# A change to a kernel

A Trainium2 kernel in Tile. Each change is traced through the code before it is run; then its result is given, and at the end why.

## The inputs

From the reference program:

~~~python
D_MODEL = 1024
BATCH = 1
SEQ = 256
DEPTH = 2
GRID_W = 64
CTX_LEN = 256
N_MIXERS = 2
N_ATT_LAYERS = (DEPTH + 1) // 2
N_SSM_LAYERS = DEPTH // 2
ATT_HEADS = 16
ATT_KV_HEADS = 4
HEAD_DIM = 64
ATT_GROUP = ATT_HEADS // ATT_KV_HEADS
ATT_DIM = ATT_HEADS * HEAD_DIM
ATT_IN_DIM = ATT_DIM + 2 * ATT_KV_HEADS * HEAD_DIM
WINDOW = 128
BLOCK = 128
SPAN = BLOCK + 2 * WINDOW
ROPE_BASE = 10000.0
ROPE_AXIS_DIM = HEAD_DIM // 2
SSM_D_INNER = 2 * D_MODEL
SSM_HEAD_DIM = 64
SSM_HEADS = SSM_D_INNER // SSM_HEAD_DIM
SSM_GROUPS = 4
SSM_GROUP_HEADS = SSM_HEADS // SSM_GROUPS
SSM_STATE = 128
SSM_CONV_W = 5
SSM_CHUNK = 128
SSM_CONV_DIM = SSM_D_INNER + 2 * SSM_GROUPS * SSM_STATE
SSM_IN_DIM = SSM_D_INNER + SSM_CONV_DIM + 2 * SSM_HEADS
SSM_NORM_GROUPS = SSM_GROUPS
FF_DIM = 4 * D_MODEL
N_MOD = 6
ALPHA = (2.0 * DEPTH) ** 0.25
BETA = (8.0 * DEPTH) ** -0.25
LN_EPS = 1e-5
RMS_EPS = 1e-5
NEG_INF = -1e30
kernel_name = 'hybrid_swa_ssd_flow_backbone'
def setup_inputs(seed: int = 0) -> dict:
    key = jax.random.key(seed)
    ks = jax.random.split(key, 24)
    f = jnp.float32
    d = D_MODEL
    def nrm(k, shape, scale):
        return jax.random.normal(k, shape, f) * scale
    dt0 = jnp.exp(jax.random.uniform(ks[15], (N_SSM_LAYERS, 2, SSM_HEADS), f, math.log(1e-3), math.log(1e-1)))
    return {
        'x': nrm(ks[0], (BATCH, SEQ, d), 1.0),
        'c': nrm(ks[1], (BATCH, d), 1.0),
        'ctx': nrm(ks[2], (BATCH, CTX_LEN, d), 1.0),
        'c_ctx': nrm(ks[3], (d,), 1.0),
        'w_mod': nrm(ks[4], (DEPTH, d, N_MOD * d), 0.5 * d ** -0.5),
        'b_mod': nrm(ks[5], (DEPTH, N_MOD * d), 0.02),
        'ln_mix_g': 1.0 + nrm(ks[6], (DEPTH, d), 0.02),
        'ln_mix_b': nrm(ks[7], (DEPTH, d), 0.02),
        'ln_ff_g': 1.0 + nrm(ks[8], (DEPTH, d), 0.02),
        'ln_ff_b': nrm(ks[9], (DEPTH, d), 0.02),
        'att_w_in': nrm(ks[10], (N_ATT_LAYERS, d, ATT_IN_DIM), d ** -0.5),
        'att_w_out': nrm(ks[11], (N_ATT_LAYERS, ATT_DIM, d), BETA * ATT_DIM ** -0.5),
        'att_sink': nrm(ks[12], (N_ATT_LAYERS, ATT_HEADS), 0.5),
        'ssm_w_in': nrm(ks[13], (N_SSM_LAYERS, d, SSM_IN_DIM), d ** -0.5),
        'ssm_conv_w': nrm(ks[14], (N_SSM_LAYERS, SSM_CONV_W, SSM_CONV_DIM), SSM_CONV_W ** -0.5),
        'ssm_conv_b': nrm(ks[16], (N_SSM_LAYERS, SSM_CONV_DIM), 0.02),
        'ssm_dt_bias': dt0 + jnp.log(-jnp.expm1(-dt0)),
        'ssm_a_log': jnp.log(jax.random.uniform(ks[17], (N_SSM_LAYERS, 2, SSM_HEADS), f, 1.0, 16.0)),
        'ssm_d': 1.0 + nrm(ks[18], (N_SSM_LAYERS, SSM_HEADS), 0.1),
        'ssm_norm_g': 1.0 + nrm(ks[19], (N_SSM_LAYERS, SSM_D_INNER), 0.02),
        'ssm_w_out': nrm(ks[20], (N_SSM_LAYERS, SSM_D_INNER, d), BETA * SSM_D_INNER ** -0.5),
        'ff_w1': nrm(ks[21], (DEPTH, d, FF_DIM), d ** -0.5),
        'ff_w2': nrm(ks[22], (DEPTH, FF_DIM, d), BETA * FF_DIM ** -0.5),
    }
def setup_inputs(seed=0):
    import zlib
    import numpy as np
    out = dict(_drawn_inputs(seed))
    spreads = {}
    factors = {'ctx': 5.478,
     'b_mod': 3.136,
     'att_sink': 64.0,
     'ssm_conv_b': 8.0,
     'ssm_d': 8.0,
     'ssm_norm_g': 36.208}
    for name, (base, spread) in spreads.items():
        noise = np.random.default_rng([zlib.crc32(name.encode()), seed]).standard_normal(out[name].shape)
        drawn = base * np.exp(spread * noise) if base else spread * noise
        out[name] = __import__('jax').numpy.asarray(drawn.astype(out[name].dtype))
    for name, factor in factors.items():
        out[name] = (out[name] * factor).astype(out[name].dtype)
    return out
~~~

## The kernel

This version passes the check below. Parts that the changes do not touch are left out, as marked.

~~~python
from contextlib import ExitStack
import numpy as np
import concourse.bass as bass
import concourse.tile as tile
from concourse import mybir
F32 = mybir.dt.float32
F32R = mybir.dt.float32r
BF16 = mybir.dt.bfloat16
AF = mybir.ActivationFunctionType
ALU = mybir.AluOpType
AX = mybir.AxisListType
PSUM = bass.MemoryType.PSUM
DRAM = bass.MemoryType.DRAM
ALPHA = 4.0 ** 0.25
EPS = 1e-5
LAG = 3
VEC = {}
_o = 0
for _n, _w in (("bmod", 96), ("mixg", 16), ("mixb", 16), ("ffg", 16), ("ffb", 16), ("convw", 120),
               ("convb", 24), ("normg", 16), ("dskip", 16), ("dtb", 1), ("alog", 1), ("sink", 16), ("c", 16)):
    VEC[_n] = (_o, _o + _w)
    _o += _w
NVEC = _o
CON = {}
# ... lines 25 to 28 left out
NCON = _o
NU = 102
NZ = 6
class Net:
    def __init__(self, tc, aps):
        self.tc, self.nc, self.a = tc, tc.nc, aps
        self.raw, self.wready, self.wpos, self.wout = None, {}, 0, 0
    def emit_w(self, n, halves=None):
        nc = self.nc
        half = n % 2
        if half == 0:
            self.raw = self.wraw.tile([128, 2048], F32, tag="raw", name=f"raw{n}")
# ... lines 41 to 43 left out
        if halves is None:
            wh = self.wsp.tile([128, 1024], F32R, tag="wh", name=f"wh{n}")
            wl = self.wsp.tile([128, 1024], F32R, tag="wl", name=f"wl{n}")
            self.wready[n] = (wh, wl)
            halves = [(wh[:, 0:512], wl[:, 0:512]), (wh[:, 512:1024], wl[:, 512:1024])]
        for q, (h, l) in enumerate(halves):
            c = slice(512 * q, 512 * q + 512)
            nc.scalar.copy(h, src[:, c])
            nc.vector.tensor_sub(l, src[:, c], h.bitcast(F32))
    def next_w(self, ahead=2):
        n = self.wout
        self.wout += 1
        while self.wpos < min(2 * NU, n + 1 + ahead):
            self.emit_w(self.wpos)
            self.wpos += 1
        wh, wl = self.wready.pop(n)
        return wh.rearrange("p (k c) -> p k c", c=128), wl.rearrange("p (k c) -> p k c", c=128)
    def gemm(self, ps, w, ah, al, c0, c1, ks=range(8)):
        mm = self.nc.tensor.matmul
        wh, wl = w
        for k in ks:
            mm(ps, wh[:, k, :], ah[k][:, c0:c1], start=(k == 0), stop=False)
            mm(ps, wh[:, k, :], al[k][:, c0:c1], start=False, stop=False)
            mm(ps, wl[:, k, :], ah[k][:, c0:c1], start=False, stop=(k == 7))
    def bank(self, tag, name, shape=(128, 512)):
        return self.ps.tile(list(shape), F32, tag=tag, name=name, bufs=dict(mm=4, aux=3, md=1)[tag])
    def vec(self, n):
        return self.vecs[:, VEC[n][0]:VEC[n][1]]
    def mods_mm(self, ps, k, wm):
        n = wm.shape[1] // 4
        for j in range(4):
            self.nc.tensor.matmul(ps[32 * j:32 * j + 32, 0:n], self.cs[:, k, :], wm[:, j * n:(j + 1) * n],
                                  start=(k == 0), stop=(k == 7))
    def mods_out(self, i, ps, n, cuts):
        nc = self.nc
        m4 = self.tmp.tile([128, 256], F32, tag="t1", name="m4")[:, :n]
        nc.scalar.copy(m4, ps[:, 0:n])
        q = n // 128
        pt = ps[:, 256:512]
        for c in range(q):
            nc.tensor.transpose(pt[:, c * 128:(c + 1) * 128], m4[:, c * 128:(c + 1) * 128], self.ident)
        ptv = pt[:, :n].rearrange("p (c j r) -> p j c r", c=q, j=4)
        for j0, w, t in cuts:
            bm = self.vec("bmod")[:, i * 48 + t:i * 48 + t + w]
            for v in range(2):
                nc.vector.tensor_tensor(self.mT[i][:, v, t:t + w].rearrange("p (j c) -> p j c", c=q),
                                        ptv[:, j0:j0 + w // q, :, v], bm.rearrange("p (j c) -> p j c", c=q),
                                        op=ALU.add)
            if 8 <= t < 16 or t == 32:
                nc.vector.tensor_scalar(self.mT[i][:, :, t:t + w], self.mT[i][:, :, t:t + w], 1.0, None, op0=ALU.add)
    def mods_load(self, i, b, k):
        wm = self.wm.tile([128, 1024], F32, tag="wm", name=f"wm{i}{b}{k}")
        self.nc.sync.dma_start(wm, self.a["w_mod"][i, b, :, k, :])
        return wm
    def mods(self, i, b, loaded=()):
        ps = self.bank("md", f"mod{i}{b}")
        for k in range(8):
            wm = loaded[k] if k < len(loaded) else self.mods_load(i, b, k)
            self.mods_mm(ps, k, wm)
            yield
        self.mods_out(i, ps, 256, [(0, 8, 8 * b)])
        yield
    def run(self, gen):
        for _ in gen:
            pass
    def affine(self, name, gv, bv, streams, scale, shift):
        nc = self.nc
        t = self.cst.tile([128, 6, 8], F32, name=name)
        for s in streams:
            nc.gpsimd.tensor_mul(t[:, 2 * s, :], gv, scale[:, s, :])
            nc.gpsimd.tensor_mul(t[:, 2 * s + 1, :], bv, scale[:, s, :])
            nc.gpsimd.tensor_add(t[:, 2 * s + 1, :], t[:, 2 * s + 1, :], shift[:, s, :])
        nc.gpsimd.tensor_scalar(t[:, 4, :], gv, ALPHA, 0.0, op0=ALU.mult, op1=ALU.add)
        nc.gpsimd.tensor_scalar(t[:, 5, :], bv, ALPHA, 0.0, op0=ALU.mult, op1=ALU.add)
        return t
    def split_u(self, s, k, src, sc, sh, uh, ul):
        nc = self.nc
        c = slice(256 * s, 256 * s + 256)
        nc.scalar.activation(uh[k][:, c], src, AF.Identity, bias=sh, scale=sc)
        t = self.tmp.tile([128, 256], F32, tag="t1", name="ut")
        nc.vector.tensor_scalar(t, src, sc, sh, op0=ALU.mult, op1=ALU.add)
        nc.vector.tensor_sub(ul[k][:, c], t, uh[k][:, c].bitcast(F32))
    def new_act(self, nm, n=8):
        return ([self.act.tile([128, 512], F32R, tag="ah", name=f"{nm}h{k}") for k in range(n)],
                [self.act.tile([128, 512], F32R, tag="al", name=f"{nm}l{k}") for k in range(n)])
    def pilot(self, s, bank):
        nc = self.nc
        p = bank[:, 256:512]
        for m in range(4):
            nc.tensor.matmul(p[32 * m:32 * m + 32, :], self.ones, self.X[s][:, m, :], start=True, stop=True)
        sm = self.tmp.tile([128, 256], F32, tag="t1", name="pil")
        nc.scalar.activation(sm, p, AF.Copy, scale=2.0)
        nc.tensor.matmul(p, self.avg, sm, start=True, stop=True)
        for h in range(4):
            x = self.X[s][:, 2 * h:2 * h + 2, :]
            nc.vector.tensor_tensor(x, x, p.unsqueeze(1).broadcast_to([128, 2, 256]), op=ALU.subtract)
    def stats(self, s, bank, m, n):
        nc = self.nc
        x = self.X[s][:, m:m + n, :]
        sq = self.t2.tile([128, 2, 256], F32, tag="t2", name=f"sq{m}")[:, :n, :]
        nc.scalar.activation(sq, x, AF.Square)
        for v, src in ((0, x), (64, sq)):
            for i in range(n):
                j = v + 32 * ((m + i) % 2)
                nc.tensor.matmul(bank[j:j + 32, 0:256], self.ones, src[:, i, :], start=(m + i < 2), stop=(m + i >= 6))
    def colsum(self, ps, src, ms):
        for m in ms:
            j = 32 * (m % 4)
            self.nc.tensor.matmul(ps[j:j + 32, :256], self.ones, src[:, m - ms[0], :], start=(m < 4), stop=(m >= 4))
    def spread(self, ps, nm):
        nc = self.nc
        sm = self.tmp.tile([128, 256], F32, tag="t1", name=f"{nm}s")
        nc.scalar.copy(sm, ps[:, :256])
        b = self.bank("aux", f"{nm}b")
        nc.tensor.matmul(b[:, :256], self.avg, sm, start=True, stop=True)
        return b[:, :256]
    def rstd(self, ps, nm, scale, eps):
        nc = self.nc
        sm = self.tmp.tile([128, 256], F32, tag="t1", name=f"{nm}s")
# ... lines 163 to 166 left out
        r = self.tmp.tile([128, 2], F32, tag="r2", name=f"{nm}r")
        nc.scalar.activation(r, t[:, 0:2], AF.Sqrt, bias=eps, scale=scale)
        nc.vector.reciprocal(r, r)
        d = self.tmp.tile([128, 256], F32, tag="t1", name=f"{nm}d")
# ... lines 171 to 176 left out
    def ln_ahead(self, s, nm, bank, X):
        nc = self.nc
        sm = self.tmp.tile([128, 256], F32, tag="t1", name=f"{nm}s")
# ... lines 180 to 185 left out
        r = self.tmp.tile([128, 2], F32, tag="r2", name=f"{nm}r")
# ... lines 187 to 190 left out
        d = self.tmp.tile([128, 256], F32, tag="t1", name=f"{nm}d")
# ... lines 192 to 202 left out
    def ln_joint(self, s, nm, mps, X):
        nc = self.nc
        mu = self.spread(mps, nm + "m")
        vps = self.bank("aux", f"{nm}v")
        for q in range(4):
            xs = X[:, 2 * q:2 * q + 2, :]
            nc.vector.tensor_tensor(xs, xs, mu.unsqueeze(1).broadcast_to([128, 2, 256]), op=ALU.subtract)
            sq = self.t2.tile([128, 2, 256], F32, tag="t2", name=f"{nm}q")
            nc.scalar.activation(sq, xs, AF.Square)
            self.colsum(vps, sq, range(2 * q, 2 * q + 2))
        return self.rstd(vps, nm + "w", 1.0, self.eps)
    def ln(self, s, nm, bank, aff, uh, ul, X, out=None, ahead=False):
        nc = self.nc
        rs = (self.ln_ahead if ahead else self.ln_joint)(s, nm, bank, X)
        for q in range(4):
            xs = X[:, 2 * q:2 * q + 2, :]
            nc.vector.tensor_tensor(xs, xs, rs.unsqueeze(1).broadcast_to([128, 2, 256]), op=ALU.mult)
            for k in (2 * q, 2 * q + 1):
                if out is not None:
                    g, b = (v[:, k:k + 1] for v in aff)
                    if k in (3, 7):
                        nc.vector.tensor_scalar(X[:, k, :], X[:, k, :], g, b, op0=ALU.mult, op1=ALU.add)
                    elif k in (1, 5):
                        nc.gpsimd.tensor_scalar(X[:, k, :], X[:, k, :], g, b, op0=ALU.mult, op1=ALU.add)
                    else:
                        nc.scalar.activation(X[:, k, :], X[:, k, :], AF.Identity, scale=g, bias=b)
                    continue
                self.split_u(s, k, X[:, k, :], aff[:, 2 * s, k:k + 1], aff[:, 2 * s + 1, k:k + 1], uh, ul)
                nc.gpsimd.tensor_scalar(X[:, k, :], X[:, k, :], aff[:, 4, k:k + 1], aff[:, 5, k:k + 1],
                                        op0=ALU.mult, op1=ALU.add)
            if out is not None:
                nc.sync.dma_start(out[:, 2 * q:2 * q + 2, :], xs)
    def proj(self, nm, ah, al, g, streams, lag, sums, off=0):
        nc = self.nc
        ws = {}
        for t in range(8 + (lag if len(streams) > 1 else 0)):
            for s in streams[::-1]:
                m = t - (lag if s == 1 else 0)
                if not 0 <= m < 8:
                    continue
                if m not in ws:
                    ws[m] = self.next_w()
                ps = self.bank("mm", f"{nm}{s}{m}")[:, :256]
                self.gemm(ps, ws[m], ah, al, 256 * s + off, 256 * s + off + 256)
                x = self.X[s][:, m, :]
                nc.vector.scalar_tensor_tensor(x, ps, g[:, s, m:m + 1], x, op0=ALU.mult, op1=ALU.add)
                if sums is not None and len(streams) > 1:
                    if m % 4 == 3:
                        if m == 3:
                            sums[s] = self.bank("aux", f"{nm}sum{s}")
                        self.colsum(sums[s], self.X[s][:, m - 3:m + 1, :], range(m - 3, m + 1))
                elif sums is not None:
                    if m == 3:
                        sums[s] = self.bank("aux", f"{nm}sum{s}")
                        self.pilot(s, sums[s])
                        self.stats(s, sums[s], 0, 2)
                        self.stats(s, sums[s], 2, 2)
                    elif m == 5:
                        self.stats(s, sums[s], 4, 2)
                    elif m > 5:
                        self.stats(s, sums[s], m, 1)
                yield s, m
    def proj_joint(self, nm, ah, al, g):
        nc = self.nc
        for m in range(8):
            w = self.next_w()
            ps = self.bank("mm", f"{nm}{m}")
            self.gemm(ps, w, ah, al, 0, 512)
            for s in range(2):
                x = self.X[s][:, m, :]
                nc.vector.scalar_tensor_tensor(x, ps[:, 256 * s:256 * s + 256], g[:, s, m:m + 1], x,
                                               op0=ALU.mult, op1=ALU.add)
            yield m
    def hidden(self, ps, c0, c1, fh, fl):
        nc = self.nc
        n = c1 - c0
        r = self.fp.tile(list(fh.shape), F32, tag="r", name="r")
        nc.scalar.activation(r[:, :n], ps, AF.Relu)
        nc.scalar.activation(fh[:, c0:c1], r[:, :n], AF.Square)
        q = self.fp.tile(list(fh.shape), F32, tag="q", name="q")
        nc.vector.tensor_mul(q[:, :n], r[:, :n], r[:, :n])
        nc.vector.tensor_sub(fl[:, c0:c1], q[:, :n], fh[:, c0:c1].bitcast(F32))
    def ff(self, nm, uh, ul, g, streams, sums, mid=None):
        joint = len(streams) > 1
        for c in range(4):
            fs = {}
            def hid(m, ss):
                if m not in fs:
                    fs[m] = (self.next_w(),
                             self.fp.tile([128, 256 * len(streams)], F32R, tag="fh", name=f"{nm}fh{m}"),
                             self.fp.tile([128, 256 * len(streams)], F32R, tag="fl", name=f"{nm}fl{m}"))
                w, fh, fl = fs[m]
                c0, c1 = 256 * ss[0], 256 * ss[-1] + 256
                ps = self.bank("mm", f"{nm}a{m}")[:, :c1 - c0]
                self.gemm(ps, w, uh, ul, c0, c1)
                self.hidden(ps, c0, c1, fh, fl)
            if joint and c == 0:
                for t in range(8 + LAG):
                    if t >= LAG:
                        hid(t - LAG, [1])
                    if t < 8:
                        hid(t, [0])
                    yield
            else:
                for m in range(8):
                    hid(m, streams)
                    yield
            fh = [fs[m][1] for m in range(8)]
            fl = [fs[m][2] for m in range(8)]
            if c < 3 and joint:
                for m in self.proj_joint(f"{nm}b{c}", fh, fl, g):
                    yield
            else:
                for s, m in self.proj(f"{nm}b{c}", fh, fl, g, streams, LAG, sums if c == 3 else None):
                    if c == 3 and m == 7 and mid is not None:
                        mid(s)
                    yield
    def rope(self, dst, src):
        nc = self.nc
        t = self.aq.tile([128, 256], F32, tag="rt", name="rt", bufs=1)
        nc.vector.tensor_mul(dst, src, self.cos)
        nc.vector.stream_shuffle(t, src, [(i + 16) % 32 for i in range(32)])
        nc.vector.tensor_mul(t, t, self.sin)
        nc.vector.tensor_add(dst, dst, t)
    def kdup(self, hi, lo, g, src):
        nc = self.nc
        a = g % 2
        for b in (a, 1 - a):
            nc.scalar.copy(hi[64 * b:64 * b + 64, g, :], src)
        for b in range(2):
            nc.vector.tensor_sub(lo[64 * b:64 * b + 64, g, :], src, hi[64 * a:64 * a + 64, g, :].bitcast(F32))
    def qsplit(self, e, o, src):
        nc = self.nc
        nc.scalar.copy(e[0:64], src[0:64])
        nc.scalar.copy(o[64:128], src[64:128])
        nc.vector.tensor_sub(e[64:128], src[0:64], e[0:64].bitcast(F32))
        nc.vector.tensor_sub(o[0:64], src[64:128], o[64:128].bitcast(F32))
    def scores(self, p, t, q):
# ... lines 341 to 344 left out
        P = [self.ap.tile([128, 512], F32, tag="P", name=f"P{p}{t}{a}", bufs=4) for a in range(2)]
        T = 1 if t < 2 else 2
        mx = self.ap.tile([128, 2, 8], F32, tag="st", name=f"st{p}{t}")
# ... lines 348 to 387 left out
    def mix(self, p, t, P):
        nc = self.nc
        g = p // 2
        PT = [self.ap.tile([128, 512], F32, tag="PT", name=f"PT{p}{t}{a}", bufs=3) for a in range(2)]
        for a in range(2):
            pt = self.bank("aux", f"pt{p}{t}{a}")
            for c in range(4):
                o = c if t < 2 else 2 * (c % 2) + c // 2
                nc.tensor.transpose(pt[:, o * 128:o * 128 + 128], P[a][:, c * 128:c * 128 + 128], self.ident)
            nc.scalar.copy(PT[a], pt)
        n, keys = (128, range(4)) if t < 2 else (256, range(2, 4))
        po = self.bank("aux", f"o{p}{t}")[:, :n]
        for i, kt in enumerate(keys):
            for a in range(2):
                nc.tensor.matmul(po[64 * a:64 * a + 64, :], self.V[:, kt, g * 64:g * 64 + 64],
                                 PT[a][:, i * n:i * n + n], start=(i == 0), stop=(i == len(keys) - 1))
        c = slice(t * 128, t * 128 + n)
        nc.scalar.copy(self.oh[p][:, c], po)
        nc.vector.tensor_sub(self.ol[p][:, c], po, self.oh[p][:, c].bitcast(F32))
    def kv_tiles(self):
        nc = self.nc
        self.krh = self.ap1.tile([128, 4, 256], F32R, name="krh")
        self.krl = self.ap1.tile([128, 4, 256], F32R, name="krl")
        self.kph = self.ap1.tile([128, 4, 256], F32R, name="kph")
        self.kpl = self.ap1.tile([128, 4, 256], F32R, name="kpl")
        self.V = self.ap1.tile([128, 4, 256], F32, name="V")
        self.sink8 = self.ap1.tile([128, 16], F32, name="sink8")
    def v_gemm(self, banks, vs, uh, ul, ks):
        mm = self.nc.tensor.matmul
        for i in range(2):
            for k in ks:
                wh, wl = (w[:, 256 * (k % 2):256 * (k % 2) + 256] for w in vs[k // 2])
                for t in range(2):
                    ps = banks[i][:, 256 * t:256 * t + 256]
                    c = slice((2 * i + t) * 128, (2 * i + t) * 128 + 128)
                    mm(ps, uh[k][:, c], wh, start=(k == 0 and t == 0), stop=False)
                    mm(ps, ul[k][:, c], wh, start=False, stop=False)
                    mm(ps, uh[k][:, c], wl, start=False, stop=(k == 7 and t == 1))
    def kv_start(self, uh, ul):
# ... lines 427 to 443 left out
        for h in range(4):
            if h < 3:
                next(quarter)
            if h < 2:
                next(quarter)
            for t in range(4):
                self.gemm(bs[t], ws[2 * (t % 2) + t // 2], uh, ul, 0, 512, range(2 * h, 2 * h + 2))
# ... lines 451 to 459 left out
    def k_rope(self, ps):
        kr = self.aq.tile([128, 256], F32, tag="kr", name="kr")
        self.rope(kr, ps[:, 0:256])
        return kr
    def k_parts(self, g, ps, kr):
        c = slice(64 * (g % 2), 64 * (g % 2) + 64)
        self.kdup(self.kph, self.kpl, g, ps[c, 256:512])
        self.kdup(self.krh, self.krl, g, kr[c, :])
    def attention(self, uh, ul, filler, k0, kr, k1, q1):
        qs = self.qs
        pend = []
        for p in range(8):
            q = qs.pop(p)
            for t in range(3):
                P = self.scores(p, t, q)
                pend.append((p, t, P))
                if p == 0 and t == 0:
                    qf = self.q_gemm(2, uh, ul, "aux")
# ... lines 478 to 480 left out
                if p == 0 and t == 1:
                    self.k_parts(2, k1, kr)
                    self.k_parts(3, k1, kr)
                for _ in range(2):
                    next(filler, None)
                if len(pend) > 1:
                    self.mix(*pend.pop(0))
                if t == 0 and p < 6:
# ... lines 489 to 493 left out
    def q_gemm(self, p, uh, ul, tag):
        w = self.next_w()
        ps = self.bank(tag, f"q{p}")
        self.gemm(ps, w, uh, ul, 0, 512)
        qf = self.ap.tile([128, 512], F32, tag="qf", name=f"qf{p}", bufs=1)
        self.nc.scalar.copy(qf, ps)
        return qf
    def q_parts(self, p, ps):
        qe = self.aq.tile([128, 512], F32R, tag="qe", name=f"qe{p}", bufs=3)
        qo = self.aq.tile([128, 512], F32R, tag="qo", name=f"qo{p}", bufs=3)
        re = self.aq.tile([128, 256], F32R, tag="re", name=f"re{p}", bufs=3)
        ro = self.aq.tile([128, 256], F32R, tag="ro", name=f"ro{p}", bufs=3)
        self.qsplit(qe, qo, ps)
        qr = self.aq.tile([128, 256], F32, tag="kr", name=f"qr{p}")
        self.rope(qr, ps[:, 0:256])
        self.qsplit(re, ro, qr)
        return qe, qo, re, ro
    def setup(self, ctx):
        tc, nc, a = self.tc, self.nc, self.a
        self.ctx = ctx
        pool = lambda n, b, **k: ctx.enter_context(tc.tile_pool(name=n, bufs=b, **k))
        self.cst = pool("cst", 1)
        self.xp = pool("xp", 1)
        self.act = pool("act", 16)
# ... lines 518 to 520 left out
        self.ps = pool("ps", 4, space=PSUM)
        self.vecs = self.cst.tile([128, NVEC], F32, name="vecs")
        nc.scalar.dma_start(self.vecs, a["vecs"])
        self.con = self.cst.tile([128, 512], F32, name="con")
        self.X = [self.xp.tile([128, 8, 256], F32, name=f"X{s}") for s in range(2)]
# ... lines 526 to 528 left out
        self.cs = self.cst.tile([128, 8, 32], F32, name="cs")
        nc.vector.memset(self.cs, 0.0)
        nc.scalar.activation(self.cs[:, :, 0:2], self.vec("c").rearrange("p (k v) -> p k v", v=2), AF.Silu)
        self.mT = [self.cst.tile([128, 2, 48], F32, name=f"mT{i}") for i in range(2)]
        self.ones = self.cst.tile([128, 32], F32, name="ones")
        nc.vector.memset(self.ones, 1.0)
        self.avg = self.cst.tile([128, 128], F32, name="avg")
        nc.vector.memset(self.avg, 1.0 / (32 * 1024))
        self.sel = self.cst.tile([128, 2], F32, name="sel")
# ... lines 538 to 540 left out
        self.eps = self.cst.tile([128, 1], F32, name="eps")
        nc.vector.memset(self.eps, EPS)
        self.identb = self.cst.tile([128, 128], BF16, name="identb")
        self.maskb = self.cst.tile([128, 256], BF16, name="maskb")
    def layer0(self):
        tc, nc, a = self.tc, self.nc, self.a
        con = self.rot = self.xp.tile([128, 512], F32, name="con0")
        self.cos, self.sin = con[:, 0:256], con[:, 256:512]
        mT = self.mT[0]
        uh, ul = self.new_act("u0")
        def quarters():
            for h in range(4):
                ps = self.bank("md", f"mod0{h}")
                for k in range(0, 8, 2):
                    wm = self.st.tile([128, 2, 512], F32, tag="wm0", name=f"wm0{h}{k}", bufs=4)
                    nc.sync.dma_start(wm, a["w_mod0"][h, :, k:k + 2, :])
                    for kk in range(2):
                        self.mods_mm(ps, k + kk, wm[:, kk, :])
                for s in range(2):
                    nc.sync.dma_start(self.X[s][:, 2 * h:2 * h + 2, :], a["xT"][s, :, 2 * h:2 * h + 2, :])
                if h == 2:
                    mask = self.st.tile([128, 256], F32, tag="mask", name="mask", bufs=1)
                    nc.sync.dma_start(self.con[:, 128:], a["con"][:, 128:512])
                    nc.sync.dma_start(con, a["con"][:, 512:1024])
                    nc.sync.dma_start(mask, a["con"][:, 1024:])
                    nc.gpsimd.tensor_copy(self.identb, self.ident)
                    nc.gpsimd.tensor_copy(self.maskb, mask)
                yield
                self.mods_out(0, ps, 128, [(0, 2, 2 * h), (2, 2, 8 + 2 * h)])
                for k in range(2 * h, 2 * h + 2):
                    for s in range(2):
                        x = self.X[s][:, k, :]
                        self.split_u(s, k, x, mT[:, s, 8 + k:9 + k], mT[:, s, k:k + 1], uh, ul)
                        nc.gpsimd.tensor_scalar(x, x, ALPHA, 0.0, op0=ALU.mult, op1=ALU.add)
                yield
        self.quarters = quarters()
        nc.scalar.dma_start(self.con[:, 0:128], a["con"][:, 0:128])
        oh, ol = self.new_act("o")
        self.oh, self.ol = oh, ol
        filler = self.chain(*[self.mods(0, b) for b in range(2, 6)], *[self.mods(1, b) for b in range(2)])
        sums = {}
        with tc.tile_pool(name="wm", bufs=2) as self.wm:
            with tc.tile_pool(name="att1", bufs=1) as self.ap1:
                self.kv_tiles()
                with tc.tile_pool(name="attq", bufs=2) as self.aq:
                    with tc.tile_pool(name="st", bufs=2) as self.st:
                        kq = self.kv_start(uh, ul)
                    with tc.tile_pool(name="att", bufs=2) as self.ap:
                        self.attention(uh, ul, filler, *kq)
            u2h, u2l = self.new_act("u1")
            with tc.tile_pool(name="t2", bufs=2) as self.t2:
                self.run(filler)
                warm = self.tmp.tile([128, 2], F32, tag="r2", name="warm")
                nc.scalar.copy(warm[:, 0:1], oh[7][:, 511:512].bitcast(F32))
                nc.scalar.activation(warm[:, 0:1], self.eps, AF.Sqrt)
                for s, m in self.proj("ao", oh, ol, mT[:, :, 16:24], (0, 1), LAG, sums):
                    if m == 7:
                        if s == 0:
                            aff = self.affine("affm0", self.vec("mixg")[:, 0:8], self.vec("mixb")[:, 0:8], (0, 1),
                                              mT[:, :, 32:40], mT[:, :, 24:32])
                        self.ln(s, f"lm0{s}", sums[s], aff, u2h, u2l, self.X[s])
                        if s == 0:
                            self.run(self.mods(1, 2))
        self.zp = self.ctx.enter_context(tc.tile_pool(name="zp", bufs=1))
        with tc.tile_pool(name="fp", bufs=2) as fp, tc.tile_pool(name="t2b", bufs=2) as self.t2, \
                tc.tile_pool(name="wm1", bufs=2) as self.wm:
            self.fp = _Multi(tc, fp, dict(fh=9, fl=9, r=2, q=2))
            self.u3 = None
            state = {}
            def mid(s):
                if "aff" not in state:
                    state["aff"] = self.affine("afff0", self.vec("ffg")[:, 0:8], self.vec("ffb")[:, 0:8], (0, 1),
                                               self.mT[1][:, :, 8:16], self.mT[1][:, :, 0:8])
                    self.u3 = self.new_act("u2")
                self.ln(s, f"lf0{s}", sums[s], state["aff"], self.u3[0], self.u3[1], self.X[s])
                self.run(self.mods(1, 3 + s))
            self.run(self.ff("f0", u2h, u2l, mT[:, :, 40:48], (0, 1), sums, mid))
    def conv(self, ps, ct, n, out):
        nc = self.nc
        y = self.sp.tile([128, 512], F32, tag="cy", name=f"cy{ct}")[:, :256 * n]
        cw = lambda k: self.vec("convw")[:, 24 * k + ct:24 * k + ct + 1]
        nc.scalar.activation(y, ps, AF.Identity, bias=self.vec("convb")[:, ct:ct + 1], scale=cw(2))
        yv = y.rearrange("p (s l) -> p s l", l=256)
        pv = ps.rearrange("p (s l) -> p s l", l=256)
        for k, d in ((0, -2), (1, -1), (3, 1), (4, 2)):
            lo, hi = max(0, -d), 256 - max(0, d)
            o = yv[:, :, lo:hi]
            nc.vector.scalar_tensor_tensor(o, pv[:, :, lo + d:hi + d], cw(k), o, op0=ALU.mult, op1=ALU.add)
        t = self.sp.tile([128, 512], F32, tag="ct", name=f"ct{ct}")[:, :256 * n]
        nc.scalar.activation(t, y, AF.Tanh, scale=0.5)
        for i, o in enumerate(out):
            c = slice(256 * i, 256 * i + 256)
            nc.vector.scalar_tensor_tensor(o, t[:, c], 1.0, y[:, c], op0=ALU.add, op1=ALU.mult)
    def xl(self):
        self.nxl += 1
        return self.X[1][:, self.nxl % 8, :]
    def dt_chain(self, uh, ul):
        nc, tc = self.nc, self.tc
        mm = nc.tensor.matmul
        wr = self.wraw.tile([128, 2048], F32, tag="raw", name="wdt")[:, :512]
        nc.sync.dma_start(wr, self.a["wdt"].rearrange("p k c -> p (k c)"))
        wh = self.wsp.tile([128, 1024], F32R, tag="wh", name="wdth")[:, :512]
        wl = self.wsp.tile([128, 1024], F32R, tag="wl", name="wdtl")[:, :512]
# ... lines 644 to 646 left out
        ps = self.bank("mm", "dt")[:64, :]
# ... lines 648 to 650 left out
        den, one = self.sp.tile([128, 256], F32, tag="xc", name="dden"), self.rot[:, :256]
        for s in range(2):
            nc.vector.tensor_scalar(x[64 * s:64 * s + 64], ps[:, 256 * s:256 * s + 256], self.vec("dtb")[:64], None,
                                    op0=ALU.add)
        st(e, x, -1.0, x, op0=ALU.mult, op1=ALU.max)
        nc.scalar.activation(e, e, AF.Exp, scale=-1.0)
        nc.vector.tensor_scalar(den, e, 2.0, None, op0=ALU.add)
        nc.vector.reciprocal(den, den)
        nc.vector.tensor_mul(e, e, den)
# ... lines 660 to 677 left out
        eQ = self.sp.tile([128, 256], F32, tag="xc", name="deQ")
# ... lines 679 to 687 left out
    def z_tile(self, j, uh, ul):
        nc = self.nc
        w = self.next_w()
        ps = self.bank("mm", f"z{j}")[:, :256]
        self.gemm(ps, w, uh, ul, 0, 256)
        z = self.zp.tile([128, 256], F32, tag="z", name=f"z{j}", bufs=6)
        t = self.rot[:, 256:512]
        nc.scalar.activation(t, ps, AF.Tanh, scale=0.5)
        nc.vector.scalar_tensor_tensor(z, t, 1.0, ps, op0=ALU.add, op1=ALU.mult)
        self.zs[j] = z
    def ssm_in(self, g, uh, ul):
# ... lines 699 to 701 left out
        G = self.G[g] = {}
        B = sp.tile([128, 512], F32, tag="B", name=f"B{g}")
        C = G["C"] = sp.tile([128, 256], F32, tag="C", name=f"C{g}")
        w = self.next_w()
        ps = self.bank("mm", f"B{g}")
# ... lines 707 to 710 left out
        ps = self.bank("mm", f"C{g}")[:, :256]
# ... lines 712 to 715 left out
        G["xt"] = [sp.tile([128, 2, 512], F32, tag=f"xt{d}", name=f"xt{g}{d}") for d in range(2)]
        xw = [sp.tile([128, 2, 512], F32, tag=f"xw{d}", name=f"xw{g}{d}") for d in range(2)]
        Bt = sp.tile([128, 2, 128], F32, tag="Bt", name=f"Bt{g}")
        for j in range(4):
# ... lines 720 to 723 left out
            xc = sp.tile([128, 256], F32, tag="xc", name=f"xc{g}{j}")
# ... lines 725 to 742 left out
            if j == 0:
# ... lines 744 to 746 left out
                cf = G["cb0"] = sp.tile([128, 384], F32, tag="cf", name=f"cf{g}")
                cb = G["cb1"] = sp.tile([128, 384], F32, tag="cb", name=f"cb{g}")
# ... lines 749 to 762 left out
        for d in range(2):
# ... lines 764 to 766 left out
            S = sp.tile([128, 512], F32, tag=f"S{d}", name=f"S{g}{d}")
# ... lines 768 to 770 left out
    def ssd(self, g, yh, yl):
# ... lines 772 to 774 left out
        G = self.G[g]
        ys = []
        rps = self.bank("aux", f"rms{g}")
        for j in range(4):
            M, Cs = [], []
            for d in range(2):
                r = 32 * d + 8 * g + 2 * j
                A = sp.tile([128, 2, 256], F32, tag="A", name=f"A{g}{j}{d}")
                E = sp.tile([128, 2, 256], F32, tag="E", name=f"E{g}{j}{d}")
                nc.sync.dma_start(A, self.dq[0, r:r + 2, :].partition_broadcast(128))
                nc.sync.dma_start(E, self.dq[1, r:r + 2, :].partition_broadcast(128))
                W = sp.tile([128, 2, 384], F32, tag="W", name=f"W{g}{j}{d}")
# ... lines 787 to 810 left out
            sq = self.tmp.tile([128, 256], F32, tag="t1", name="ysq")
# ... lines 812 to 816 left out
        for j in range(4):
# ... lines 818 to 822 left out
            nc.vector.tensor_sub(L, y, H.bitcast(F32))
        yield
    def weave(self, a, b, per=1):
        for _ in a:
            for _ in range(per):
                next(b, None)
        for _ in b:
            pass
    def layer1(self):
        tc, nc, a = self.tc, self.nc, self.a
        uh, ul = self.u3
        mT = self.mT[1]
        yh, yl = self.new_act("y")
        self.zs, self.G, self.nxl = {}, {}, 0
        self.eps4 = self.cst.tile([128, 1], F32, name="eps4")
        nc.vector.memset(self.eps4, 4 * EPS)
        self.dsk = self.cst.tile([128, 16], F32, name="dsk")
        nc.gpsimd.tensor_scalar(self.dsk, self.vec("dskip"), 0.5, 0.0, op0=ALU.mult, op1=ALU.add)
        self.sT = self.cst.tile([128, 2, 192], F32, name="sT")
        self.aneg = self.cst.tile([128, 1], F32, name="aneg")
        nc.scalar.activation(self.aneg, self.vec("alog"), AF.Exp)
        with tc.tile_pool(name="dq", bufs=1, space=DRAM) as dqp:
            dq = dqp.tile([2, 64, 256], F32, name="dq")
            self.dq = dq
            with tc.tile_pool(name="sp", bufs=2) as sp:
# ... lines 848 to 851 left out
                self.dt_chain(uh, ul)
                self.run(self.ssm_in(0, uh, ul))
                for g in range(1, 4):
                    self.weave(self.ssd(g - 1, yh, yl), self.ssm_in(g, uh, ul))
                gm = mT[:, :, 16:24]
                self.weave(self.ssd(3, yh, yl), self.proj("so0", yh, yl, gm, (0,), 0, None))
        aff = self.affine("affm1", self.vec("mixg")[:, 8:16], self.vec("mixb")[:, 8:16], (0,),
                          mT[:, :, 32:40], mT[:, :, 24:32])
        u4h, u4l = self.new_act("u4")
        sums = {}
        with tc.tile_pool(name="t2c", bufs=2) as self.t2, tc.tile_pool(name="wm2", bufs=8) as self.wm, \
                tc.tile_pool(name="fp1", bufs=2) as fp:
            wm = []
            for s, m in self.proj("so1", yh, yl, gm, (0,), 0, sums, off=256):
                wm.append(self.mods_load(1, 5, m))
            self.ln(0, "lm1", sums[0], aff, u4h, u4l, self.X[0], ahead=True)
            self.run(self.mods(1, 5, wm))
            self.fp = _Multi(tc, fp, dict(fh=9, fl=9, r=2, q=2))
            self.run(self.ff("f1", u4h, u4l, mT[:, :, 40:48], (0,), sums))
            self.ln(0, "lf1", sums[0], (self.vec("ffg")[:, 8:16], self.vec("ffb")[:, 8:16]), None, None, self.X[0],
                    out=a["out"], ahead=True)
    def chain(self, *gs):
        for g in gs:
            yield from g
class _Multi:
    def __init__(self, tc, pool, bufs):
        self.pool, self.bufs = pool, bufs
    def tile(self, shape, dt, tag, name):
        return self.pool.tile(shape, dt, tag=tag, name=name, bufs=self.bufs[tag])
def units(w):
    k, n = w.shape
    return w.reshape(8, 128, n // 256, 2, 128).transpose(2, 1, 3, 0, 4).reshape(n // 256, 128, 2048)
def layout(i):
    f = np.float32
    x, ctx = np.asarray(i["x"]), np.asarray(i["ctx"])
    i = {k: np.asarray(v) for k, v in i.items()}
    xT = np.stack([t[0].T.reshape(8, 128, 256).transpose(1, 0, 2) for t in (x, ctx)])
    win = i["att_w_in"][0]
    wv = win[:, 1280:].reshape(8, 128, 256).transpose(1, 0, 2).reshape(1, 128, 2048)
    down = lambda w: [units(w[c * 1024:(c + 1) * 1024]) for c in range(w.shape[0] // 1024)]
    sin = i["ssm_w_in"][0]
    z, xs, B, C = sin[:, :2048], sin[:, 2048:4096], sin[:, 4096:4608], sin[:, 4608:5120]
    ff = lambda l: [w for c in range(4) for w in (units(i["ff_w1"][l][:, c * 1024:(c + 1) * 1024]),
                                                 units(i["ff_w2"][l][c * 1024:(c + 1) * 1024]))]
    tiles = [z[:, :128 * NZ]]
    for g in range(4):
        tiles += [B[:, g * 128:(g + 1) * 128], C[:, g * 128:(g + 1) * 128], xs[:, g * 512:(g + 1) * 512],
                  z[:, max(g * 512, 128 * NZ):(g + 1) * 512]]
    wall = np.concatenate(
        [units(win[:, 1024:1280]), units(win[:, :256]), wv, units(win[:, 256:1024])] + down(i["att_w_out"][0]) + ff(0)
        + [units(np.concatenate(tiles, axis=1))] + down(i["ssm_w_out"][0]) + ff(1))
    col = lambda v: v.reshape(-1, 128).T
    pad = lambda v: np.concatenate([v, np.zeros((128 - len(v), 1), f)])
    vecs = np.concatenate(
        [col(i["b_mod"]), col(i["ln_mix_g"]), col(i["ln_mix_b"]), col(i["ln_ff_g"]), col(i["ln_ff_b"]),
         col(i["ssm_conv_w"][0]), col(i["ssm_conv_b"][0]), col(i["ssm_norm_g"][0]),
         col(np.repeat(i["ssm_d"][0], 64)),
         pad(i["ssm_dt_bias"].reshape(64, 1)), np.tile(i["ssm_a_log"].reshape(64, 1), (2, 1)),
         np.broadcast_to(i["att_sink"][0], (128, 16)),
         np.stack([i["c"][0], i["c_ctx"]]).reshape(2, 8, 128).transpose(2, 1, 0).reshape(128, 16)], axis=1)
    wm = i["w_mod"].reshape(2, 8, 128, 6, 1024).transpose(0, 3, 2, 1, 4)
    wm0 = np.concatenate([wm[0, 0].reshape(128, 8, 4, 256), wm[0, 1].reshape(128, 8, 4, 256)], axis=-1)
    wm0 = wm0.transpose(2, 0, 1, 3)
    wdt = sin[:, 5120:].reshape(8, 128, 64).transpose(1, 0, 2)
    return {"xT": xT, "wall": wall, "vecs": vecs, "w_mod": wm, "w_mod0": wm0, "wdt": wdt, "con": consts()}
def consts():
    f = np.float32
    p = np.arange(128)
    inv = (f(10000.0) ** (-np.arange(0, 32, 2, dtype=f) / f(32))).astype(f)
    tok = np.arange(256)
    ang = np.where((p[:, None] % 64) < 32, (tok // 64)[None, :], (tok % 64)[None, :]).astype(f) * inv[p % 16][:, None]
    sgn = np.where(p % 32 < 16, -1.0, 1.0)[:, None]
    i, j = p[:, None], p[None, :]
    m0 = np.where(j + 128 - i > 128, -8e30, 0.0)
    m1 = np.where(i + 128 - j > 128, -8e30, 0.0)
    return np.concatenate([np.eye(128), 0.125 * (j >= i), np.full((128, 128), 0.125), 0.125 * (i >= j),
                           np.cos(ang.astype(np.float64)), sgn * np.sin(ang.astype(np.float64)), m0, m1], axis=1).astype(f)
def kernel(**inputs):
    from contextlib import ExitStack
    import concourse.bacc as bacc
    from concourse.bass_utils import run_bass_kernel_spmd
    arrays = {k: np.ascontiguousarray(v) for k, v in layout(inputs).items()}
    nc = bacc.Bacc("TRN2", target_bir_lowering=False, num_devices=1)
    aps = {k: nc.dram_tensor(f"in_{k}", v.shape, F32, kind="ExternalInput").ap() for k, v in arrays.items()}
    aps["out"] = nc.dram_tensor("out_0_dram", (128, 8, 256), F32, kind="ExternalOutput").ap()
    with tile.TileContext(nc) as tc, ExitStack() as ctx:
        net = Net(tc, aps)
        net.setup(ctx)
# ... lines 940 to 945 left out
~~~

## The check

Each version is built for the chip and then run in the instruction-level simulator with its race detector on. The run must end, and the outputs must be finite and agree with the reference within bounds. A version can fail by a data race, a semaphore race, a deadlock, NaN or inf, wrong values, a read of memory that it has not written, or a refusal by the build. The simulator fills memory that was never written with NaN and refuses most reads of bytes that still belong to an earlier tile. Tile gives a tile its slot at its first write; tiles of one tag take their slots in the order in which the code first writes them, while other ready work may be reordered; a deadlock over slots is found when the kernel is built.

## Change 1, to the kernel above

~~~diff
--- before.py
+++ after.py
@@ -74,7 +74,7 @@
         for j in range(4):
             self.nc.tensor.matmul(ps[32 * j:32 * j + 32, 0:n], self.cs[:, k, :], wm[:, j * n:(j + 1) * n],
                                   start=(k == 0), stop=(k == 7))
-    def mods_out(self, i, ps, n, cuts):
+    def mods_out(self, i, ps, n, cuts, streams=(0, 1)):
         nc = self.nc
         m4 = self.tmp.tile([128, 256], F32, tag="t1", name="m4")[:, :n]
         nc.scalar.copy(m4, ps[:, 0:n])
@@ -85,12 +85,13 @@
         ptv = pt[:, :n].rearrange("p (c j r) -> p j c r", c=q, j=4)
         for j0, w, t in cuts:
             bm = self.vec("bmod")[:, i * 48 + t:i * 48 + t + w]
-            for v in range(2):
+            for v in streams:
                 nc.vector.tensor_tensor(self.mT[i][:, v, t:t + w].rearrange("p (j c) -> p j c", c=q),
                                         ptv[:, j0:j0 + w // q, :, v], bm.rearrange("p (j c) -> p j c", c=q),
                                         op=ALU.add)
             if 8 <= t < 16 or t == 32:
-                nc.vector.tensor_scalar(self.mT[i][:, :, t:t + w], self.mT[i][:, :, t:t + w], 1.0, None, op0=ALU.add)
+                m = self.mT[i][:, streams[0]:streams[-1] + 1, t:t + w]
+                nc.vector.tensor_scalar(m, m, 1.0, None, op0=ALU.add)
     def mods_load(self, i, b, k):
         wm = self.wm.tile([128, 1024], F32, tag="wm", name=f"wm{i}{b}{k}")
         self.nc.sync.dma_start(wm, self.a["w_mod"][i, b, :, k, :])
@@ -102,6 +103,25 @@
             self.mods_mm(ps, k, wm)
             yield
         self.mods_out(i, ps, 256, [(0, 8, 8 * b)])
+        yield
+    def mods_sums(self, i, b, streams):
+        nc = self.nc
+        acc = [self.fm.tile([128, 1024], F32, tag=f"ma{s}", name=f"ma{i}{b}{s}") for s in streams]
+        for k in range(8):
+            wm = self.mods_load(i, b, k)
+            for s, t in zip(streams, acc):
+                c = self.cs[:, k, s:s + 1]
+                if k == 0:
+                    nc.vector.tensor_scalar(t, wm, c, None, op0=ALU.mult)
+                else:
+                    nc.vector.scalar_tensor_tensor(t, wm, c, t, op0=ALU.mult, op1=ALU.add)
+                yield
+        ps = self.bank("md", f"mod{i}{b}")
+        for j in range(4):
+            for n, s in enumerate(streams):
+                nc.tensor.matmul(ps[32 * j:32 * j + 32, 0:256], self.unit[:, s, :], acc[n][:, 256 * j:256 * j + 256],
+                                 start=(n == 0), stop=(n == len(streams) - 1))
+        self.mods_out(i, ps, 256, [(0, 8, 8 * b)], streams)
         yield
     def run(self, gen):
         for _ in gen:
@@ -481,7 +501,7 @@
                 if p == 0 and t == 1:
                     self.k_parts(2, k1, kr)
                     self.k_parts(3, k1, kr)
-                for _ in range(2):
+                for _ in range(1 + (t == 1)):
                     next(filler, None)
                 if len(pend) > 1:
                     self.mix(*pend.pop(0))
@@ -530,6 +550,10 @@
         nc.vector.memset(self.cs, 0.0)
         nc.scalar.activation(self.cs[:, :, 0:2], self.vec("c").rearrange("p (k v) -> p k v", v=2), AF.Silu)
         self.mT = [self.cst.tile([128, 2, 48], F32, name=f"mT{i}") for i in range(2)]
+        self.unit = self.cst.tile([128, 2, 32], F32, name="unit")
+        nc.gpsimd.memset(self.unit, 0.0)
+        for s in range(2):
+            nc.gpsimd.memset(self.unit[:, s, s:s + 1], 1.0)
         self.ones = self.cst.tile([128, 32], F32, name="ones")
         nc.vector.memset(self.ones, 1.0)
         self.avg = self.cst.tile([128, 128], F32, name="avg")
@@ -577,7 +601,7 @@
         nc.scalar.dma_start(self.con[:, 0:128], a["con"][:, 0:128])
         oh, ol = self.new_act("o")
         self.oh, self.ol = oh, ol
-        filler = self.chain(*[self.mods(0, b) for b in range(2, 6)], *[self.mods(1, b) for b in range(2)])
+        filler = self.chain(*[self.mods(0, b) for b in range(2, 5)])
         sums = {}
         with tc.tile_pool(name="wm", bufs=2) as self.wm:
             with tc.tile_pool(name="att1", bufs=1) as self.ap1:
@@ -599,11 +623,9 @@
                             aff = self.affine("affm0", self.vec("mixg")[:, 0:8], self.vec("mixb")[:, 0:8], (0, 1),
                                               mT[:, :, 32:40], mT[:, :, 24:32])
                         self.ln(s, f"lm0{s}", sums[s], aff, u2h, u2l, self.X[s])
-                        if s == 0:
-                            self.run(self.mods(1, 2))
         self.zp = self.ctx.enter_context(tc.tile_pool(name="zp", bufs=1))
         with tc.tile_pool(name="fp", bufs=2) as fp, tc.tile_pool(name="t2b", bufs=2) as self.t2, \
-                tc.tile_pool(name="wm1", bufs=2) as self.wm:
+                tc.tile_pool(name="fm", bufs=1) as self.fm, tc.tile_pool(name="wm1", bufs=2) as self.wm:
             self.fp = _Multi(tc, fp, dict(fh=9, fl=9, r=2, q=2))
             self.u3 = None
             state = {}
@@ -613,8 +635,12 @@
                                                self.mT[1][:, :, 8:16], self.mT[1][:, :, 0:8])
                     self.u3 = self.new_act("u2")
                 self.ln(s, f"lf0{s}", sums[s], state["aff"], self.u3[0], self.u3[1], self.X[s])
-                self.run(self.mods(1, 3 + s))
-            self.run(self.ff("f0", u2h, u2l, mT[:, :, 40:48], (0, 1), sums, mid))
+            sums_of = self.chain(self.mods_sums(0, 5, (0, 1)), self.mods_sums(1, 0, (0, 1)),
+                                 self.mods_sums(1, 1, (0, 1)), *[self.mods_sums(1, b, (0,)) for b in range(2, 6)])
+            for n, _ in enumerate(self.ff("f0", u2h, u2l, mT[:, :, 40:48], (0, 1), sums, mid)):
+                for _ in range(0 if n < 3 else 3 if n < 9 else 2):
+                    next(sums_of, None)
+            self.run(sums_of)
     def conv(self, ps, ct, n, out):
         nc = self.nc
         y = self.sp.tile([128, 512], F32, tag="cy", name=f"cy{ct}")[:, :256 * n]
@@ -859,13 +885,9 @@
                           mT[:, :, 32:40], mT[:, :, 24:32])
         u4h, u4l = self.new_act("u4")
         sums = {}
-        with tc.tile_pool(name="t2c", bufs=2) as self.t2, tc.tile_pool(name="wm2", bufs=8) as self.wm, \
-                tc.tile_pool(name="fp1", bufs=2) as fp:
-            wm = []
-            for s, m in self.proj("so1", yh, yl, gm, (0,), 0, sums, off=256):
-                wm.append(self.mods_load(1, 5, m))
+        with tc.tile_pool(name="t2c", bufs=2) as self.t2, tc.tile_pool(name="fp1", bufs=2) as fp:
+            self.run(self.proj("so1", yh, yl, gm, (0,), 0, sums, off=256))
             self.ln(0, "lm1", sums[0], aff, u4h, u4l, self.X[0], ahead=True)
-            self.run(self.mods(1, 5, wm))
             self.fp = _Multi(tc, fp, dict(fh=9, fl=9, r=2, q=2))
             self.run(self.ff("f1", u4h, u4l, mT[:, :, 40:48], (0,), sums))
             self.ln(0, "lf1", sums[0], (self.vec("ffg")[:, 8:16], self.vec("ffb")[:, 8:16]), None, None, self.X[0],
@@ -931,7 +953,7 @@
     import concourse.bacc as bacc
     from concourse.bass_utils import run_bass_kernel_spmd
     arrays = {k: np.ascontiguousarray(v) for k, v in layout(inputs).items()}
-    nc = bacc.Bacc("TRN2", target_bir_lowering=False, num_devices=1)
+    nc = bacc.Bacc("TRN2", target_bir_lowering=False, num_devices=1, dynamic_dma_scratch_size=8192)
     aps = {k: nc.dram_tensor(f"in_{k}", v.shape, F32, kind="ExternalInput").ap() for k, v in arrays.items()}
     aps["out"] = nc.dram_tensor("out_0_dram", (128, 8, 256), F32, kind="ExternalOutput").ap()
     with tile.TileContext(nc) as tc, ExitStack() as ctx:
~~~

### Trace

1. Hunks in order.
 - `mods_out` gains `streams`. The bias add loops over it and the "+1" runs on a slice of `self.mT[i]`.
 - New `mods_sums` uses tags `ma0`/`ma1` in `self.fm` ([128, 1024] F32, 4 KiB each), tag `wm`, and one `md` bank.
 - Attention's filler pace changes from 2 to `1 + (t == 1)`.
 - New constant `unit` [128, 2, 32].
 - The filler is cut to blocks 2, 3 and 4 of layer 0, and `mods(1, 2)` is removed.
 - Pool `fm` is added, `mods(1, 3 + s)` leaves `mid`, and `sums_of` is woven into `ff("f0")`.
 - Layer 1 loses `wm2` and `mods(1, 5, wm)`.
 - `Bacc` gets `dynamic_dma_scratch_size=8192`.

2. Is the algebra the same? Before, row v of quadrant j was the sum over k and p of `cs[p,k,v] * wm[p, 256j+c]`. Now `acc[s][p, col]` starts at k=0 as `wm * c`, and k=1..7 add `wm * c + t`, with `c = self.cs[:, k, s:s + 1]`. The final matmul computes `unit[:, s, :].T @ acc`. Column s of `unit[:, s, :]` is ones and the other 31 columns are zero, so row s holds the partition sum and the other rows get zero. With n=0 then n=1 accumulating, row 0 is block 0's value plus 0, and row 1 is 0 plus the other. After transpose, `ptv[..., v]` reads r=v within each 32-group. Only the rounding order changes, and all of it is fp32.

3. PSUM flags: the order is j outer, n inner. For j=0, n=0 has start and n=1 adds; then j=1 starts. Could j=1's start clear j=0's bits? The Trainium skill's PSUM page states that the clear covers the bank times the quadrants written. Each j writes exactly one 32-partition quadrant, and j=0's group is finished by then, so its data remain. With `streams=(0,)`, start and stop are both true on the one matmul. The output is 256 fp32, half a bank; the transposes then use columns 256:512 after the copy into `m4`, all in one tile that Tile orders.

4. Operand legality: `tensor_scalar(t, wm, c, None, op0=ALU.mult)` takes a [128, 1] F32 pointer scalar, the same form as the `dtb` add. `scalar_tensor_tensor(t, wm, c, t, ...)` works element by element with output equal to in1, both from partition 0. That meets the Trainium skill's advice that two SBUF inputs of one VectorE instruction start in the same quadrant. `unit` is written by GpSimd memsets, SBUF only: zero first, then `unit[:, 0, 0:1]` and `unit[:, 1, 1:2]` to 1.0. They overlap on one tile and Tile orders them. The PE reads come much later and follow them in code order.

5. Is `mT[0][:, :, 40:48]` written before `ff` reads it? `mods_sums(0, 5, (0, 1))` yields 16 times in the k loop and once after `mods_out`, so the 17th `next` performs the write. n=0..2 give none; n=3..8 give 3 each, 18 in all, so block 5 is written at n=8. The first reader is `proj_joint` at c=0, after the 8 + 3 = 11 hidden yields (n=0..10). The write precedes the read in code by two trips.

6. Is `mT[1]` 0:16 ready for `mid`? Three two-stream blocks need 51 nexts: 18 by n=8, then 33 at 2 per trip, which ends at n=25. The yields before c=3's projection are 19 + 16 + 16 + 8 = 59, and `mid(0)` comes at m=7 of that, later still. `affine` for `afff0` reads both streams of 8:16 and 0:8, and blocks (1, 0) and (1, 1) were written for both. The +1 at t=8 covers `streams[0]:streams[-1] + 1` = 0:2.

7. Blocks (1, 2) to (1, 5) write stream 0 only. Who reads stream 1 of them? `so0`, `so1` and `f1` use `(0,)` and read `g[:, s, m:m + 1]` with s=0. `affm1` passes `(0,)`, and `affine` loops `for s in streams`. For t=32 the +1 slice is 0:1, so no unwritten bytes are touched there. Four blocks of 9 nexts bring the total to 87, ending near n=43, inside `ff`; `self.run(sums_of)` closes any remainder. The omitted parts of `ssm_in` and `ssd` are not visible for another `mT` read; none is printed.

8. Layer 0 filler: three blocks of 9 yields make 27. Attention's 24 trips give 1 + 2 + 1 per p, 32 in all, so all are emitted; `self.run(filler)` follows regardless. `proj("ao")` reads 16:24 (block 2), and `affm0` reads 32:40 (block 4) and 24:32 (block 3), all written. The removed `mods(1, 2)` had its only readers in layer 1, covered by step 7.

9. Slots and cycles: `wm` has 2 slots. Load k+2 waits for both stream operations on tile k, which need only that DMA, `cs` and `acc`. `ma0` and `ma1` have one slot each; the next block's first write at k=0 waits for the previous block's 8 matmuls (4 for one stream), which need `md`, freed by the previous `mods_out`. Could an `md` holder wait on a later `wm`? The bank is first written only after all eight k trips, so each wait points to earlier code. `mods` for block 4 finished its bank before `fm` opens. `self.fm` and `self.wm` are read lazily, first at n=3, inside the `with`, and `run(sums_of)` is inside too.

10. Names in layer 1: with `wm2` gone, nothing printed after it calls `mods_load`. `self.run(self.proj(...))` consumes the same generator, filling `sums[0]` at m=3 as before. `self.t2` and `self.fp` are still set.

11. Space: `fm` adds 8 KiB and `unit` 256 B per partition, at a point where `act` takes 64 KiB, `fp` 44, `X` 16, `wm1` 8 and `zp` 6. The pools `wraw`, `wsp` and `tmp` are declared in omitted lines, so the total cannot be formed. The scratch argument asks for 8 KiB instead of the 16 KiB carve-out the Trainium skill gives, which would offset `fm`, though not the 256 B. That scratch serves SWDGE descriptors; every printed DMA is on `nc.sync` or `nc.scalar`, so the smaller ring loses no printed user.

12. Weighing: no printed line yields a race, stale read, cycle or wrong value. The riskiest new access is the `f0` read of `mT[0][:, :, 40:48]`, closed by the 18 nexts by n=8 against 17 needed and a first read after n=10. The remaining doubt is the space total and the unseen handling of the scratch argument. The forecast is a pass.

Verdict before the run: it passes the check (chance of passing: 86 in 100).

### Result

The version passed the check. It also gave the right result on a Trainium2 chip.

## Why change 1 passed

A near version read memory that it had not written, or went out of bounds:

~~~text
RuntimeError: Attempt to read data for sbuf tensor mT0_84 (id: 11) accessed memory that's uninitialized
~~~

From that version to this one:

~~~diff
--- before.py
+++ after.py
@@ -639,5 +639,5 @@
                                  self.mods_sums(1, 1, (0, 1)), *[self.mods_sums(1, b, (0,)) for b in range(2, 6)])
             for n, _ in enumerate(self.ff("f0", u2h, u2l, mT[:, :, 40:48], (0, 1), sums, mid)):
-                for _ in range(0 if n < 3 else 2):
+                for _ in range(0 if n < 3 else 3 if n < 9 else 2):
                     next(sums_of, None)
             self.run(sums_of)
~~~

The most fragile place is the gate `mT[:, :, 40:48]`, which `proj_joint` reads as `g[:, s, m:m + 1]`. Here it is produced by a generator drawn inside the loop that consumes it. By the code, the 17th `next` of `mods_sums(0, 5, (0, 1))` performs that write: 16 yields in the k loop, then `mods_out`. The `c == 0` hidden pass yields at n=0..10. The first `scalar_tensor_tensor` with `g` is then emitted on the resume after the n=10 body, before yield n=11.

`3 if n < 9` gives 3 draws at each of n=3..8, so 18 by n=8, and the write precedes the read.

The near version drew 2 from n=3: 16 by n=10, with the 17th only in the n=11 body. The read of `mT0` was thus emitted ahead of its writer, and Tile can order a read only after writes already in the code. The message names `mT0_84` as uninitialized. It gives no columns, so 40:48 is the likely place, and the count fits exactly: one draw short. The rule comes from the code and the message.

The trace in hindsight. The forecast was right, and step 5 decided it: 17 draws needed, 18 made by n=8, first read after n=10. Recounted, 51, 59, 27, 32 and 87 also hold, as does n=25 for the third block. Step 5 did not note that a flat 2 per trip falls one draw short, which is how narrow the margin is.

Step 11 rested on omitted pool declarations and left the space total and the scratch argument open; the build and the chip run settle both for this version. Step 7's doubt about unprinted `mT` reads in `ssm_in` and `ssd` is settled too: the simulator refused no such read.

To carry over. When a producer generator is drawn a fixed number of times per trip of its consumer's loop, count the draw that performs the write against the trip whose resume emits the first read, including that the loop body runs after the yield.
